# A change to a kernel

A Trainium2 kernel in raw Bass. Each change is traced through the code before it is run; then its result is given, and at the end why.

## The inputs

From the reference program:

~~~python
D_MODEL = 1024
BATCH = 1
SEQ = 256
DEPTH = 2
DN_HEAD_DIM = 128
DN_HEADS = D_MODEL // (2 * DN_HEAD_DIM)
DN_WIDTH = DN_HEADS * DN_HEAD_DIM
DN_CONV = 5
DN_CHUNK = 64
HG_EXPAND = 128
HG_HEAD_DIM = 128
HG_HEADS = D_MODEL // (2 * HG_HEAD_DIM)
HG_KEY_WIDTH = HG_HEADS * HG_EXPAND
HG_VAL_WIDTH = HG_HEADS * HG_HEAD_DIM
HG_CHUNK = 32
D_FF = 2816
FFN_CONV = 3
EPS = 1e-6
IN_SIZES = (3 * DN_WIDTH, DN_WIDTH, 2 * DN_HEADS, 2 * DN_HEADS,
            HG_KEY_WIDTH, HG_KEY_WIDTH, HG_KEY_WIDTH, HG_VAL_WIDTH, HG_VAL_WIDTH,
            D_MODEL, D_MODEL)
IN_COLS = 4 * DN_WIDTH + 4 * DN_HEADS + 3 * HG_KEY_WIDTH + 2 * HG_VAL_WIDTH + 2 * D_MODEL
HEAD_DIM = 64
N_HEADS = D_MODEL // HEAD_DIM
A_KV_HEADS = 4
CMP_BLOCK = 32
CMP_STRIDE = 16
CMP_HIDDEN = 256
SEL_BLOCK = 64
N_SELECT = 16
WINDOW_A = 512
QUERY_BLOCK = 128
B_KV_HEADS = 2
WINDOW_B = 128
N_A_LAYERS = max(1, DEPTH // 2)
CONV_WIDTH = 3
ROPE_THETA = 10000.0
NEG = -1e30
FORCE = 1e6
def setup_inputs(seed=0):
    out = dict(first_inputs(seed))
    for name, value in second_inputs(seed + 1).items():
        if name != "x":
            out[name + "_2"] = value
    return out
def setup_inputs(seed=0):
    import zlib
    import numpy as np
    out = dict(_drawn_inputs(seed))
    spreads = {}
    factors = {'dn_norm': 4.406,
     'hg_norm': 4.816,
     'ffn_conv_bias': 3.147,
     'norm_attn_2': 6.011,
     'norm_ffn_2': 2.77,
     'kv_norm_2': 8.0,
     'b_sinks_2': 9.368,
     'ffn_conv_b_2': 2.82,
     'final_norm_2': 8.061}
    for name, (base, spread) in spreads.items():
        noise = np.random.default_rng([zlib.crc32(name.encode()), seed]).standard_normal(out[name].shape)
        drawn = base * np.exp(spread * noise) if base else spread * noise
        out[name] = jnp.asarray(drawn.astype(out[name].dtype))
    for name, factor in factors.items():
        out[name] = (out[name] * factor).astype(out[name].dtype)
    return out
~~~

## The kernel

This version passes the check below. Parts that the changes do not touch are left out, as marked.

~~~python
import numpy as np
from contextlib import ExitStack
import concourse.bass as bass
from concourse import mybir
F = mybir.dt.float32
R = mybir.dt.float32r
U8 = mybir.dt.uint8
ALU = mybir.AluOpType
ACT = mybir.ActivationFunctionType
AX = mybir.AxisListType.X
NEG = -1e30
EPS = 1e-6
# ... lines 13 to 15 left out
def par_layout():
    at, n = {}, 0
    for name, w in [("mix_norm", 16), ("ffn_norm", 16), ("final_norm", 8), ("norm_attn_2", 16),
# ... lines 19 to 22 left out
        at[name] = n
# ... lines 24 to 37 left out
    def up(self, *key, of=None):
        self.n += self.by
        if key:
            self.value[key] = self.n
        if of is not None:
            of.append((self.h, self.n))
        return self.h, self.by
# ... lines 45 to 47 left out
        key = key if isinstance(key, tuple) else (key,)
# ... lines 49 to 60 left out
    def give(self, *key):
        self.free.append((self.bank[key], key))
# ... lines 63 to 68 left out
class Waits:
    def __init__(self, e):
        self.e, self.seen = e, {}
    def wait_ge(self, h, v):
        if v > self.seen.get(id(h), 0):
            self.seen[id(h)] = v
            self.e.wait_ge(h, v)
# ... lines 76 to 80 left out
def program(nc, a):
    P_AT, P_W = par_layout()
    ctx = ExitStack()
    with ctx:
        def sb(name, w, dt=F):
            return ctx.enter_context(nc.sbuf_tensor(name, [128, w], dt))
        def line(name, by=1):
            lines.append(Line(ctx.enter_context(nc.semaphore(name)), by))
            return lines[-1]
# ... lines 90 to 92 left out
        XH, XL = sb("XH", 2048, R), sb("XL", 2048, R)
        X = sb("X", 2048)
# ... lines 95 to 99 left out
        SM = sb("SM", 512)
        ONES = sb("ONES", 128)
        with nc.sbuf_tensor("SB", [128, 13312], F) as SB:
            pass
        sb("SB_low", 8704)
        XH2, XL2 = sb("XH2", 2048, R), sb("XL2", 2048, R)
        sb("SB_high", 512)
        with nc.sbuf_tensor("SA", [128, 11280], F) as SA:
# ... lines 108 to 114 stand in the diff
        s_mv = line("s_mv_loaded", 16)
        s_w2, s_cd, s_out = line("s_w2_loaded", 16), line("s_cd_loaded", 16), line("s_out_stored", 16)
        def par(name, i=0, n=1):
            return PR[:, P_AT[name] + i:P_AT[name] + i + n]
        def cn(name, w=128):
            return C[:, CN[name]:CN[name] + w]
        def fence(*key):
            return P[key], A[key], V[key]
# ... lines 123 to 126 left out
        WFN, rsT = SM[:, 236:244], SM[:, 244:246]
# ... lines 128 to 131 left out
        NORM = {"m0": ("mix_norm", 0), "m1": ("mix_norm", 8), "f0": ("ffn_norm", 0), "f1": ("ffn_norm", 8),
# ... lines 133 to 150 left out
            for c in range(4):
                plan.append((a[f"w_out{l}"][c], 2048))
        def ffn_plan(up, down):
            for c in range(11):
                plan.append((up[c], 2048))
                plan.append((up[11 + c], 2048))
            for c in range(11):
                plan.append((down[c], 2048))
# ... lines 159 to 165 stand in the diff
            else:
                plan.append((a["a_w_gl"], 8 * 48) if c == 10 else (a["a_w_in"][c], 2048))
        for c in range(4):
            plan.append((a["a_w_out"][c], 2048))
        ffn_plan(a["f2_in0"], a["f2_out0"])
        plan.append((a["b_w_kv"][0], 2048))
        for c in range(4):
            plan.append((a["b_w_q"][c], 2048))
# ... lines 174 to 196 left out
        it, hq = SA[:, 3072:4096], SA[:, 4096:5120]
# ... lines 198 to 259 left out
        KZ, VP = SA[:, 2048:6144], SA[:, 6144:9216]
# ... lines 261 to 269 left out
        hid = SB[:, 10240:10496].rearrange("p (n k g c) -> p n k g c", n=2, k=2, g=4)
# ... lines 271 to 273 left out
        KC = SB[:, 1024:1152]
        KCv = KC.rearrange("p (g r n) -> p g r n", g=4, r=2)
# ... lines 276 to 284 left out
        r1, n1, n2 = (SB[:, 3072 + 256 * i:3328 + 256 * i] for i in range(3))
# ... lines 286 to 291 left out
        def kz(g, r, wd):
            return KZ[:, (g * 2 + r) * 512:(g * 2 + r) * 512 + 512].rearrange("p (x n) -> p x n", x=2)[:, :, 0:wd]
        def kzs(g, r):
            return KZ[:, (g * 2 + r) * 256:(g * 2 + r) * 256 + 256]
        def v_blocks(x, n):
            return VP[:, x * 1536:x * 1536 + n * 192].rearrange("p (b r d) -> p b r d", b=n, r=3)
        def vz(block, r):
            at = block * 192 + (64 if r == 0 else 0)
            return VP[:, at:at + 128]
        def tensor(e):
            w = Waits(e)
# ... lines 303 to 312 left out
            def chunk():
                i = next(use)
                w.wait_ge(*A["w hi", i])
                w.wait_ge(*V["w lo", i])
                return i, half(WH, i), half(WL, i)
# ... lines 318 to 320 left out
            def feat(key, nk=8, st=None, width=256, xh=XH, xl=XL, xo=0, ready=x_halves, opens=None):
                i, wh, wl = chunk()
                for g in range(0, width // 128, 2):
                    p = bank(*key, g // 2)
                    for k in range(nk):
                        if k == 6 and opens is not None:
                            square_sum(opens)
                        x = slice((xo + k) * 256, (xo + k) * 256 + 256)
                        ready(st, xo + k)
                        for j in range(2):
                            s = slice(k * width + (g + j) * 128, k * width + (g + j) * 128 + 128)
                            o = p[:, j * 256:j * 256 + 256]
                            mm(o, wh[:, s], xh[:, x], k == 0 and j == 0, False)
                            mm(o, wh[:, s], xl[:, x], False, False)
                            last = mm(o, wl[:, s], xh[:, x], False, k == nk - 1)
                    last.then_inc(*P.up("ps", *key, g // 2))
                P.note("w", i)
# ... lines 338 to 345 left out
            def tokm(key, st):
                i, wh, wl = chunk()
                p = bank(*key)
                for j in range(2):
                    pairs = []
                    for k in range(8):
                        s, x = slice(k * 256, k * 256 + 256), slice(k * 256 + j * 128, k * 256 + j * 128 + 128)
                        pairs.append((XH[:, x], XL[:, x], wh[:, s], wl[:, s]))
                    last = tri(p[:, j * 256:j * 256 + 256], pairs, st)
                last.then_inc(*P.up("ps", *key))
                P.note("w", i)
# ... lines 357 to 372 left out
            def square_sum(st):
                p = bank("sq", st)
                w.wait_ge(*V["ones"])
                w.wait_ge(*V["sq sum", st, 3])
                mm(p[:, 0:256], ones, SQ[0][:, 0:256], True, False)
                last = mm(p[:, 0:256], ones, SQ[0][:, 256:512], False, True)
                if st == "n":
                    w.wait_ge(*V["sq sum", "n2", 3])
                    mm(p[:, 256:512], ones, SQ2[0][:, 0:256], False, False)
                    last = mm(p[:, 256:512], ones, SQ2[0][:, 256:512], False, True)
                last.then_inc(*P.up("ps", "sq", st))
                ps.give("sq", st)
            def rs_turned(st):
                p = bank(st, "rsT")
                w.wait_ge(*A["rs", st])
                for j in range(2):
                    last = tr(p[:, j * 16:j * 16 + 16], rs[0:16, j * 128:j * 128 + 128], k=16)
                last.then_inc(*P.up("ps", st, "rsT"))
                ps.give(st, "rsT")
            def project(st, after, nxt, xh, xl, xo=0):
                P.note("sq", nxt)
                for c in range(4):
                    feat((st, "out", c), st=after, xh=xh, xl=xl, xo=xo)
                    ps.give(st, "out", c, 0)
                P.note("f0", nxt)
            def mixer(l):
# ... lines 399 to 404 left out
                for c in range(6):
                    feat((st, "qkv", c), st=st, opens=None if c else st)
# ... lines 407 to 413 left out
                for c in range(2):
                    feat((st, "hq", c), st=st)
                    ps.give(st, "hq", c, 0)
                    if c == 0:
                        turned((st, "abT"), 16, abT, V["ab", st])
                        rs_turned(st)
                feat((st, "f", 0), st=st)
                ps.give(st, "abT")
                feat((st, "f", 1), st=st)
# ... lines 423 to 442 left out
                for h in range(4):
# ... lines 444 to 468 left out
                    if h < 2:
                        feat((st, "f", h + 2), st=st)
                    else:
                        tokm((st, "it", h - 2), st)
# ... lines 473 to 524 left out
                def zproj(c):
                    feat((st, "zp", c), st=st)
                    ps.give(st, "zp", c, 0)
                def gate(c):
                    feat((st, "gate", c), st=st)
# ... lines 530 to 608 left out
                def y_halves(_, k):
                    w.wait_ge(*A["y hi", st, k // 2])
                    w.wait_ge(*V["y lo", st, k // 2])
                for c in range(2):
                    feat((st, "bdn", c), 4, width=512, xh=INH, xl=INL, ready=y_halves)
                    for n in range(2):
                        ps.give(st, "bdn", c, n)
                    feat((st, "bhg", c), 4, width=512, xh=INH, xl=INL, xo=4, ready=y_halves)
# ... lines 617 to 619 left out
            def down(st, nxt):
                banks = [bank(st, "down", n) for n in range(4)]
                P.note("sq", nxt)
# ... lines 623 to 642 left out
                P.note("f0", nxt)
            def ffn(st, nxt):
                for c in range(11):
                    feat((st, "a", c), st=st, opens=None if c else st)
                    feat((st, "u", c), st=st)
                    ps.give(st, "a", c, 0)
                    ps.give(st, "u", c, 0)
                P.note("f0", st + "down")
                down(st, nxt)
            def rope_tile(key, src, plain, rot, n=256):
# ... lines 653 to 655 left out
                mm(p[:, 256:256 + n], rot, src, True, True).then_inc(*P.up("ps", *key))
# ... lines 657 to 661 left out
            def nsa():
# ... lines 663 to 671 left out
                def hidden(n, hf):
# ... lines 673 to 675 left out
                    p = ps[st, "hid", n]
# ... lines 677 to 679 left out
                    last.then_inc(*P.up("ps", st, "hid", n, hf))
                    P.note("w", i)
                    if hf:
                        ps.give(st, "hid", n)
                def hidden_turn(n):
                    p = bank(st, "hidT", n)
                    w.wait_ge(*A["hid", st, n])
# ... lines 687 to 692 left out
                    w.wait_ge(*A["k raw", n])
                    for g in range(4):
                        rope_tile((st, "rope k", n, g), kr[:, (g // 2) * 256:(g // 2) * 256 + 256],
                                  (d0, d1)[g % 2], (dr0, dr1)[g % 2])
                def q_chunk(c):
                    feat((st, "q", c), st=st)
                    ps.give(st, "q", c, 0)
                feat((st, "kc"), st=st, opens=st)
# ... lines 701 to 716 stand in the diff
                rope_k(1)
                narrow((st, "gl"), 48, st)
                hidden(1, 1)
                q_chunk(0)
                turned((st, "glT"), 48, glT, V["gl", st])
                ps.give(st, "glT")
                hidden_turn(0)
                hidden_turn(1)
                q_chunk(1)
                p = bank(st, "kcc")
                w.wait_ge(*s_w2["w2"])
# ... lines 728 to 749 left out
                P.note("fs", st)
                def cmp_scores():
                    p = bank(st, "cs")
                    w.wait_ge(*V["KC"])
                    w.wait_ge(*V["rope q", st, 7])
                    for j in range(2):
                        for i in range(8):
                            c = (j * 8 + i) * 32
                            last = mm(p[:, c:c + 32], Q[:, i * 256 + j * 128:i * 256 + j * 128 + 128],
                                      KC[:, i // 2 * 32:i // 2 * 32 + 32], c == 0, True)
# ... lines 760 to 766 left out
                                      PC[:, j * 256 + hf * 128:j * 256 + hf * 128 + 128])
                    last.then_inc(*P.up("ps", st, "pct"))
                    ps.give(st, "pct")
                def scores(h):
                    t_, r, g = h // 2, h % 2, h // 4
                    w.wait_ge(*V["rope q", st, t_])
                    for j in range(2):
                        wd = 128 * (j + 1)
# ... lines 775 to 781 stand in the diff
                            .then_inc(*P.up("ps", st, "sc", h, j))
                def turn(h):
                    pb = PBu[h % 3]
                    w.wait_ge(*V["weighed", st, h])
                    for j in range(2):
                        p, at = bank(st, "tu", h, j), 256 * j
                        for c in range(2 * (j + 1)):
                            last = tr(p[:, c * 128:c * 128 + 128], pb[:, at + c * 128:at + c * 128 + 128])
                        last.then_inc(*P.up("ps", st, "tu", h, j))
                    for j in range(2):
                        ps.give(st, "tu", h, j)
                def av(h):
                    t_, r, g = h // 2, h % 2, h // 4
                    pt = PTu[h % 2]
# ... lines 796 to 802 stand in the diff
                        for x in range(2):
                            for k in range(j + 1):
                                c = 256 * j + (x * (j + 1) + k) * 128
                                last = mm(o, vz(x * 8 + k * 4 + g, r), pt[:, c:c + 128], (r, j, x) == (0, 0, 0), False)
                    if r:
                        w.wait_ge(*V["VCp"])
                        w.wait_ge(*A["PcT"])
                        last = mm(p[:, 0:256], VCp[:, t_ * 128:t_ * 128 + 128], PcT[:, t_ // 4 * 256:t_ // 4 * 256 + 256], False, True)
                    last.then_inc(*P.up("ps", st, "av", h))
                    if r:
                        ps.give(st, "av", t_)
# ... lines 814 to 822 stand in the diff
                            cmp_scores()
                        if h == 4:
                            cmp_turn()
                    if 0 <= h - 2 < 16:
                        turn(h - 2)
                    if h < 16:
                        for j in range(2):
                            ps.give(st, "sc", h, j)
# ... lines 831 to 835 left out
            def swa():
                st = "s"
                feat((st, "kv"), st="sk", xh=XH2, xl=XL2, opens=st)
                ps.give(st, "kv", 0)
                def heads_kv():
                    w.wait_ge(*A["kv"])
                    p = bank(st, "kvT")
                    for j in range(2):
                        last = tr(p[:, j * 128:j * 128 + 128], kv[:, 256 + j * 128:384 + j * 128])
                    last.then_inc(*P.up("ps", st, "kvT"))
# ... lines 846 to 848 left out
                    ps.give(st, "kvT")
                def q_chunk(c):
                    feat((st, "q", c), st=st)
                    ps.give(st, "q", c, 0)
                q_chunk(0)
                rs_turned(st)
                heads_kv()
                q_chunk(1)
                rope_q(st, 0)
                P.note("fs", st)
# ... lines 859 to 865 stand in the diff
                        mm(p[:, 0:128], Q[:, t_ * 256:t_ * 256 + 128], k[:, 0:128], True, False)
                        mm(p[:, 128:384], Q[:, t_ * 256 + 128:t_ * 256 + 256], k, False, False)
                        mm(p[:, 128:256], id16, mp16, False, False)
                        mm(p[:, 0:512].rearrange("p (a b) -> p a b", a=2)[:, :, 0:128], id16,
                           mb16.unsqueeze(1).to_broadcast([128, 2, 128]), False, True).then_inc(*P.up("ps", st, "sc", t_, r))
                def turn(t_):
                    pb = PBu[t_ % 3]
                    w.wait_ge(*V["weighed", st, t_])
                    for r in range(2):
                        p = bank(st, "tu", t_, r)
                        for c in range(3):
                            last = tr(p[:, c * 128:c * 128 + 128], pb[:, r * 384 + c * 128:r * 384 + c * 128 + 128])
                        last.then_inc(*P.up("ps", st, "tu", t_, r))
                    for r in range(2):
                        ps.give(st, "tu", t_, r)
# ... lines 881 to 887 stand in the diff
                        mm(p[:, 0:256], vz(g, r), pt[:, 0:256], r == 0, False)
                        last = mm(p[:, 128:256], vz(2 + g, r), pt[:, 256:384], False, r == 1)
                    last.then_inc(*P.up("ps", st, "av", t_))
                    ps.give(st, "av", t_)
                for t_ in range(8 + 3):
                    if t_ < 8:
                        scores(t_)
# ... lines 895 to 906 left out
            P.note("sq", "m0")
            P.note("f0", "m0")
# ... lines 909 to 916 left out
        def scalar(e):
            w = Waits(e)
# ... lines 919 to 925 left out
            def waits(*pairs):
                for s in pairs:
                    w.wait_ge(*s)
# ... lines 929 to 938 left out
            def chunk():
                at["use"] += 1
                split_to(at["use"] + NWS - 1)
            def square(st, n, added):
                waits(added, *fence("sq", st))
                act(SQ[n], X[:, 512 * n:512 * n + 512], ACT.Square, "sq", st, n)
            def rms(st):
                waits(P["ps", "sq", st], V["eps"], V["nw", st])
                act(rs, ps["sq", st][:, 0:256], ACT.Ln, "ln", st, bias=eps, scale=1.0 / 1024, of=ps.out("sq", st))
                w.wait_ge(*A["ln", st])
                act(rs, rs, ACT.Exp, "rs", st, scale=-0.5)
            def upper(st, n, added, free):
                waits(added, *free)
                for k in (2 * n, 2 * n + 1):
                    s = slice(k * 256, k * 256 + 256)
                    e.mul(halves_of(st)[0][:, s], X[:, s], norm_gain(st, k)).then_inc(*A.up("x hi", st, k))
            def project(st, nxt, free):
                A.note("sq", nxt)
# ... lines 957 to 961 left out
                A.note("f0", nxt)
            def mixer(l):
                st = f"m{l}"
                f0 = fence("f0", st)
                rms(st)
                tables("silu_and_others")
                def finish(c):
                    waits(V["conv", st, c], *f0)
# ... lines 970 to 973 left out
                for c in range(6):
# ... lines 975 to 977 left out
                    waits(V["scaled", st, c], *f0)
# ... lines 979 to 1012 left out
                def logs(c):
# ... lines 1014 to 1016 left out
                    waits(A["f exp", st, c], *(f0 if c < 2 else [V["k out", st, c - 2]]))
# ... lines 1018 to 1031 left out
                for h in range(4):
# ... lines 1033 to 1046 left out
                    if h >= 2:
                        c = h - 2
                        waits(P["ps", st, "it", c], V["rsT", st])
                        for j in range(2):
                            e.mul(v3(it, 2)[:, j, c * 256:c * 256 + 256], v3(ps[st, "it", c][:, :], 2)[:, j], rsT[:, j:j + 1]) \
# ... lines 1052 to 1056 left out
                f2 = fence("f2", st)
# ... lines 1058 to 1123 left out
                f3 = fence("f3", st)
# ... lines 1125 to 1195 left out
            def down(st, nxt):
                A.note("sq", nxt)
                for c in range(9):
                    chunk()
                up = P["f0", st + "down"]
                for n in range(4):
# ... lines 1202 to 1206 left out
                    if nxt == "n":
                        waits(*fence("sq", nxt))
                        for k in (0, 1):
                            s = slice((2 * n + k) * 256, (2 * n + k) * 256 + 256)
                            act(SQ2[n][:, k * 256:k * 256 + 256], X[:, s], ACT.Square, "sq2", n,
                                scale=par("final_norm", 2 * n + k))
# ... lines 1213 to 1217 left out
                A.note("f0", nxt)
            def ffn1(l):
                st = f"f{l}"
                f0 = fence("f0", st)
                rms(st)
                tables("silu_and_others")
                def upper_in(c):
                    waits(V["in", st, c], *f0)
                    cp(INH[:, c * 512:c * 512 + 512], F1[c % 3][:, 512:1024], "in hi", st, c)
                for c in range(11):
                    chunk()
                    b, x, t = F1[c % 3], FR[c % 2], FT[c % 2]
                    waits(V["scaled", st, c, 0], *f0)
# ... lines 1231 to 1247 left out
            def ffn2(l):
                st = f"g{l}"
                f0 = fence("f0", st)
                rms(st)
                tables("silu_and_others")
                def upper_in(c):
                    waits(V["in", st, c], *f0)
                    cp(INH[:, c * 512:c * 512 + 512], F2[c % 3][:, 1024:1536], "in hi", st, c)
                for c in range(11):
                    chunk()
                    b, x, t = F2[c % 3], FR[c % 2], FT[c % 2]
                    for part in range(2):
                        waits(V["scaled", st, c, part], *f0)
# ... lines 1261 to 1278 left out
            def nsa():
                st = "n"
                f0 = fence("f0", st)
                waits(P["ps", "sq", st], *f0)
                act(n1, ps["sq", st][:, 0:256], ACT.Ln, "ln1", bias=eps, scale=1.0 / 1024, of=ps.out("sq", st))
                w.wait_ge(*A["ln1"])
                act(n2, n1, ACT.Exp, "r1 sq", scale=-1.0)
                act(r1, n1, ACT.Exp, "r1", scale=-0.5)
                w.wait_ge(*V["sq2 r1"])
# ... lines 1288 to 1292 left out
                chunk()
                def hidden(n, hf):
                    chunk()
                    if hf:
                        w.wait_ge(*P["ps", st, "hid", n, 1])
                        act(HID[n], ps[st, "hid", n][0:60, 0:256], ACT.Gelu_apprx_tanh, "hid", st, n, of=ps.out(st, "hid", n))
                def k_raw(n):
                    chunk()
# ... lines 1301 to 1308 stand in the diff
                hidden(1, 1)
                tables("exp_and_others")
                for c in range(4):
                    chunk()
                    w.wait_ge(*P["ps", st, "q", c, 0])
                    cp(RAWQ[:, c * 512:c * 512 + 512], ps[st, "q", c, 0][:, :], "q raw", st, c, of=ps.out(st, "q", c, 0))
                    if c == 0:
                        w.wait_ge(*P["ps", st, "glT"])
                        act(gl, v3(ps[st, "glT"][:, 0:96], 2), ACT.Exp, "gl exp", scale=-1.0, of=ps.out(st, "glT"))
                A.note("fs", st)
                fs = fence("fs", st)
# ... lines 1320 to 1326 stand in the diff
                    s, pb = stn[h % 3], PBu[h % 3]
                    waits(*fs)
                    if h > 2:
                        w.wait_ge(*P["ps", st, "tu", h - 3, 1])
                    for i, (j, x, at, wd) in enumerate(parts):
                        w.wait_ge(*V["max", st, h, j])
                        e.activation(pb[:, at:at + wd], ps[st, "sc", h, j][:, x * wd:x * wd + wd], ACT.Exp, bias=s[:, i:i + 1],
# ... lines 1334 to 1337 left out
                    for j in range(2):
                        w.wait_ge(*P["ps", st, "tu", h, j])
                        cp(PTu[h % 2][:, 256 * j:256 + 512 * j], ps[st, "tu", h, j][:, 0:256 + 256 * j], "pt", st, h, of=ps.out(st, "tu", h, j))
                def av(h):
                    t_ = h // 2
                    if h % 2:
                        w.wait_ge(*P["ps", st, "av", h])
# ... lines 1345 to 1352 stand in the diff
                        w.wait_ge(*V["pc in"])
                        o = PC.rearrange("p (h n) -> p h n", n=16)[:, :, 0:15]
                        act(o, o, ACT.Exp, "pc exp")
                    if h == 4:
                        w.wait_ge(*P["ps", st, "pct"])
                        cp(PcT, ps[st, "pct"][:, :], "PcT", of=ps.out(st, "pct"))
                    if 0 <= h - 2 < 16:
# ... lines 1360 to 1363 left out
                project("no", "g0", fs)
            def swa():
                st = "s"
                f0 = fence("f0", st)
                rms(st)
                chunk()
                waits(P["ps", st, "kv", 0], *f0)
# ... lines 1371 to 1377 stand in the diff
                    chunk()
                    w.wait_ge(*P["ps", st, "q", c, 0])
                    cp(RAWQ[:, c * 512:c * 512 + 512], ps[st, "q", c, 0][:, :], "q raw", st, c, of=ps.out(st, "q", c, 0))
                q_raw(0)
                heads_kv()
                tables("exp_and_others")
                q_raw(1)
                A.note("fs", st)
                fs = fence("fs", st)
                def soft(t_):
                    s, pb = sts[t_ % 3], PBu[t_ % 3]
                    waits(*fs)
# ... lines 1390 to 1420 left out
                project("so", "g1", fs)
            w.wait_ge(*s_par["par"])
            tables("natural_log_exp_and_others")
            A.note("sq", "m0")
# ... lines 1425 to 1429 left out
            A.note("f0", "m0")
# ... lines 1431 to 1438 left out
        def vector(e):
            w = Waits(e)
# ... lines 1441 to 1452 left out
            def waits(*pairs):
                for s in pairs:
                    w.wait_ge(*s)
# ... lines 1456 to 1465 left out
            def chunk(n=1):
                for _ in range(n):
                    at["use"] += 1
                    split_to(at["use"] + NWS - 2)
            def lower(st, n):
                xh, xl = halves_of(st)
                for k in (2 * n, 2 * n + 1):
                    s = slice(k * 256, k * 256 + 256)
                    w.wait_ge(*A["x hi", st, k])
                    stt(xl[:, s], X[:, s], norm_gain(st, k), xh[:, s].bitcast(F), ALU.mult, ALU.subtract, "x lo", st, k)
            def squares(st, n, tiles=SQ, name=None, key="sq"):
# ... lines 1477 to 1479 left out
                w.wait_ge(*A[(key, st, n) if key == "sq" else (key, n)])
                if n > 1:
                    w.wait_ge(*V["sq sum", name, n - 1])
                tt(tiles[0], tiles[0], tiles[n], ALU.add, "sq sum", name, n)
            def added(st, n, bank, half_=False):
                s = slice(n * 512, n * 512 + 512)
                w.wait_ge(*P["ps", *bank])
                if half_:
                    stt(X[:, s], ps[bank][:, :], 0.5, X[:, s], ALU.mult, ALU.add, "x", st, n, of=ps.out(*bank))
                else:
                    tt(X[:, s], X[:, s], ps[bank][:, :], ALU.add, "x", st, n, of=ps.out(*bank))
            def project(st, nxt, half_=False):
                V.note("sq", nxt)
# ... lines 1493 to 1498 left out
                V.note("f0", nxt)
# ... lines 1500 to 1502 left out
            def turn_rs(st, by):
                w.wait_ge(*P["ps", st, "rsT"])
                ts(rsT, ps[st, "rsT"][:, 0:32].rearrange("p (j n) -> p j n", j=2)[:, :, 0], by, None, ALU.mult, None, "rsT", st,
                   of=ps.out(st, "rsT"))
# ... lines 1507 to 1535 left out
            def mixer(l):
                st = f"m{l}"
                f0 = fence("f0", st)
                waits(A["rs", st], *f0)
# ... lines 1540 to 1562 left out
                for c in range(2):
                    chunk()
                    scaled(hq[:, c * 512:c * 512 + 512], (st, "hq", c, 0), "hq", st, c)
                    if c == 0:
                        turn_rs(st, 128.0 ** -0.5)
# ... lines 1568 to 1571 left out
                def forget(c):
                    E_ = HT[c % 2][0]
                    waits(P["ps", st, "f", c, 0], *(f0 if c < 2 else [V["k out", st, c - 2]]))
# ... lines 1575 to 1599 left out
                waits(P["ps", st, "abT"], *f0)
# ... lines 1601 to 1619 left out
                waits(V["g", st], *f0, *(P["ps", st, "l2", n] for n in range(4)))
# ... lines 1621 to 1652 left out
                f2 = fence("f2", st)
# ... lines 1654 to 1754 left out
                f3 = fence("f3", st)
# ... lines 1756 to 1818 left out
            def down(st, nxt):
                V.note("sq", nxt)
# ... lines 1821 to 1835 left out
                V.note("f0", nxt)
# ... lines 1837 to 1845 left out
            def ffn1(l):
                st = f"f{l}"
                waits(A["rs", st], *fence("f0", st))
# ... lines 1849 to 1877 left out
            def ffn2(l):
                st = f"g{l}"
                waits(A["rs", st], *fence("f0", st))
# ... lines 1881 to 1912 left out
            def scale_x(st, wname, factors, out):
                for k in range(8):
                    s = slice(k * 256, k * 256 + 256)
                    stt(out[:, s], X[:, s], par(wname, k), factors, ALU.mult, ALU.mult, "x", st, k // 2)
            def rope_q(st, c):
                for i in (2 * c, 2 * c + 1):
# ... lines 1919 to 1923 left out
                    tt(tmp, ps[key][:, 256:512], SINq, ALU.mult, "q rot", st, i, of=ps.out(*key))
                    tt(Q[:, s], RAWQ[:, s], COSq, ALU.mult, "q rot", st, i)
                    w.wait_ge(*V["q rot", st, i])
                    tt(Q[:, s], Q[:, s], tmp, ALU.add, "rope q", st, i)
            def rope_k(bank, out, i, *key):
                p, tmp, a_ = ps[bank], TMP[:, (i % 2) * 256:(i % 2) * 256 + 256], KA[:, (i % 2) * 256:(i % 2) * 256 + 256]
                w.wait_ge(*P["ps", *bank])
                tt(tmp, p[:, 256:512], SINr, ALU.mult, "k rot", *key, of=ps.out(*bank))
                tt(a_, p[:, 0:256], COSr, ALU.mult, "k rot", *key, of=ps.out(*bank))
                w.wait_ge(*V["k rot", *key])
                for r in range(2):
                    h = slice(64 * r, 64 * r + 64)
                    tt(out[r][h], a_[h], tmp[h], ALU.add, *key)
            def angles(st):
                waits(A["rs", st], *fence("f0", st))
                tt(COSr, COS, rs, ALU.mult, "angles", st)
# ... lines 1940 to 1949 stand in the diff
                tt(n2, n2, ps["sq", st][:, 256:512], ALU.mult, "sq2 r1", of=ps.out("sq", st))
                waits(A["ln2"], A["ln1"])
                tt(n1, n1, n2, ALU.add, "ln sum")
# ... lines 1953 to 1966 stand in the diff
                        w.wait_ge(*P["ps", st, "cx", n, g])
                        pv = ps[st, "cx", n, g][:, 0:256].rearrange("p (i q) -> p q i", q=16)
                        tt(cxv[n][0:64, :, g * 15:g * 15 + 15], pv[0:64, :, 0:15], pe[0:64], ALU.add, of=ps.out(st, "cx", n, g))
                        tt(cxv[n][64:128, :, g * 15:g * 15 + 15], pv[64:128, :, 1:16], pe[64:128], ALU.add, "cx", st, n,
                           of=ps.out(st, "cx", n, g))
                def hidden_turn(n):
                    w.wait_ge(*P["ps", st, "hidT", n])
                    cp(hid[:, n, :, :, 0:15], ps[st, "hidT", n][:, 0:120].rearrange("p (k g c) -> p k g c", k=2, g=4), "hidT", n,
                       of=ps.out(st, "hidT", n))
                def keys(n):
                    for g in range(4):
                        if n or g:
                            w.wait_ge(*V["rope k", n if g else 0, g - 1 if g else 3])
                        rope_k((st, "rope k", n, g), [kz(g, r, 256)[:, n] for r in range(2)], g, "rope k", n, g)
# ... lines 1981 to 1990 stand in the diff
                w.wait_ge(*V["rope k", 1, 3])
                e.memset(PC, 0.0).then_inc(*V.up("PC 0"))
                chunk()
# ... lines 1994 to 2008 stand in the diff
                for kt in range(2):
                    for hf in range(2):
                        cp(hidE[:, (2 * kt + hf) * 128:(2 * kt + hf) * 128 + 128].rearrange("p (g r c) -> p g r c", g=2, r=4),
                           hid[:, 1, kt, 2 * hf:2 * hf + 2].unsqueeze(2).to_broadcast([128, 2, 4, 16]), "hidE")
                chunk()
                w.wait_ge(*P["ps", st, "kcc"])
                cp(kcr, ps[st, "kcc"][:, 0:64], "kcr", of=ps.out(st, "kcc"))
                w.wait_ge(*V["rope k", 1, 3])
                rope_q(st, 0)
                waits(P["ps", st, "vcc"], s_mv["mv"], A["r1"])
                for hf in range(2):
                    tt(VCp[:, hf * 512:hf * 512 + 512].rearrange("p (t c) -> p t c", t=4),
                       ps[st, "vcc"][:, hf * 128:hf * 128 + 128].unsqueeze(1).to_broadcast([128, 4, 128]),
                       MV.rearrange("p (t c) -> p t c", t=4), ALU.mult, "VCp", of=ps.out(st, "vcc"))
                chunk()
                cc = C[:, CN_CC:CN_CC + 15].unsqueeze(1).to_broadcast([128, 4, 15])
                cs = C[:, CN_CS:CN_CS + 15].unsqueeze(1).to_broadcast([128, 4, 15])
                w.wait_ge(*P["ps", st, "kcrot"])
# ... lines 2027 to 2033 stand in the diff
                rope_q(st, 1)
                chunk()
                rope_q(st, 2)
                V.note("fs", st)
                fs = fence("fs", st)
                def cmp_soft(part):
                    o4 = pcv[:, :, :, 0:15]
# ... lines 2041 to 2063 left out
                def tops(h):
# ... lines 2065 to 2067 left out
                    for j in range(2):
                        wd = 128 * (j + 1)
                        waits(P["ps", st, "sc", h, j], *fs)
# ... lines 2071 to 2078 left out
                    w.wait_ge(*V["inv g", st, h])
                    for i, (j, x, at_, wd) in enumerate(parts):
                        ts(pb[:, at_:at_ + wd], pb[:, at_:at_ + wd], s[:, 8 + i:9 + i], None, ALU.mult, None, "weighed", st, h)
                def av(h):
                    t_ = h // 2
                    if h % 2:
                        s = slice(t_ * 256, t_ * 256 + 256)
                        w.wait_ge(*A["o hi", st, t_])
# ... lines 2087 to 2093 stand in the diff
                    if h < 16:
                        tops(h)
                    if 2 <= h < 4:
                        cmp_soft(h - 2)
                    if 0 <= h - 1 < 16:
                        weigh(h - 1)
                    if h >= 3:
                        av(h - 3)
                project("no", "g0")
# ... lines 2103 to 2116 stand in the diff
                w.wait_ge(*V["rope ks", 1])
                rope_q(st, 0)
                V.note("fs", st)
                fs = fence("fs", st)
                def tops(t_):
                    s = sts[t_ % 3]
                    if t_ > 2:
                        w.wait_ge(*V["weighed", st, t_ - 3])
                    for r in range(2):
                        p = ps[st, "sc", t_, r]
                        waits(P["ps", st, "sc", t_, r], *fs)
# ... lines 2128 to 2168 left out
            tt(WFN, par("final_norm", 0, 8), par("norm_attn_2", 0, 8), ALU.mult, "wfn")
            V.note("sq", "m0")
# ... lines 2171 to 2176 left out
            V.note("f0", "m0")
# ... lines 2178 to 2186 left out
            scale_x("fin2", "final_norm_2", rs, dst)
        def sync(e):
            w = Waits(e)
# ... lines 2190 to 2201 left out
            for n in range(4):
                e.dma_start(X[:, 512 * n:512 * n + 512], a["xt"][:, 512 * n:512 * n + 512]).then_inc(*s_x[n].up("x"))
# ... lines 2204 to 2207 left out
            for i in range(2, len(plan)):
                if i in CD_LOADS:
                    st = CD_LOADS[i]
                    for s in fence("f0", st):
                        w.wait_ge(*s)
                    e.dma_start(CD, a["cd"]).then_inc(*s_cd.up(st))
                    if st == "n":
                        e.dma_start(W2, a["cmp_w2"]).then_inc(*s_w2.up("w2"))
                        e.dma_start(MV, a["mv"]).then_inc(*s_mv.up("mv"))
                load(i)
# ... lines 2218 to 2224 stand in the diff
        for s in lines:
            s.restart()
        block = ctx.enter_context(nc.Block())
        @block.sync
        def _(e):
            sync(e)
        @block.tensor
        def _(e):
            tensor(e)
        @block.scalar
        def _(e):
            scalar(e)
# ... lines 2237 to 2242 stand in the diff
    s, t = p[:, None], p[None, :]
    cn = np.zeros((128, CN_W), f)
    def put(name, m):
        cn[:, CN[name]:CN[name] + 128] = m
    put("ident", s == t)
    put("TU", s <= t)
    put("TL", s >= t)
    put("MF", np.where(s <= t, 0, NEG))
# ... lines 2251 to 2254 left out
    rot = (s == swap[None, :]).astype(f)
    put("ROT", rot)
# ... lines 2257 to 2269 left out
    mk = np.zeros((128, 3, 7, 128), f)
    for lv in range(7):
        b = 2 << lv
        same = s // b == t // b
# ... lines 2274 to 2284 left out
def layout(i):
# ... lines 2286 to 2292 left out
    a["par"] = np.ascontiguousarray(np.concatenate([
        fm(i["mix_norm"]), fm(i["ffn_norm"]), fm(i["final_norm"]), fm(i["norm_attn_2"]), fm(i["norm_ffn_2"]),
# ... lines 2295 to 2318 left out
    w1 = i["a_cmp_w1_2"][0].reshape(2, 2, 2, 8, 64, 256)
    a["cmp_w1"] = np.ascontiguousarray(w1.transpose(0, 2, 1, 4, 3, 5)).reshape(4, 128, 2048)
    w2 = i["a_cmp_w2_2"][0].reshape(2, 2, 128, 64)
    w2 = np.stack([w2, w2], axis=3)
    a["cmp_w2"] = np.ascontiguousarray(w2.transpose(2, 0, 1, 3, 4)).reshape(128, 512)
# ... lines 2324 to 2336 left out
~~~

## The check

Each version is built for the chip and then run in the instruction-level simulator with its race detector on. The run must end, and the outputs must be finite and agree with the reference within bounds. A version can fail by a data race, a semaphore race, a deadlock, NaN or inf, wrong values, a read of memory that it has not written, or a refusal by the build. The simulator fills memory that was never written with NaN and refuses most reads of bytes that still belong to an earlier tile. The race detector takes semaphore waits and drains, with what follows from them, as order. Queue order serves between TensorE's matmuls and transposes, except in the row-tile case below; on another engine it does not order a compute instruction's write after an earlier compute instruction's read, whatever the distance. It also counts as data races, when nothing orders them, two engines on one PSUM bank and 32-partition quadrant, reads included; two matmuls from different row tiles of one tiling mode into one bank and quadrant; and two Pool instructions in which different Q7 cores both read or both write the same 16 partitions, the cores being counted from each operand's start partition. A wait on an engine's compute instruction covers its earlier compute instructions. Most reads of SBUF or PSUM bytes last written under another tensor's name are refused, padding included.

## Change 1, to the kernel above

~~~diff
--- before.py
+++ after.py
@@ -108,7 +108,7 @@
             pass
         INH, INL = sb("INH", 22 * 256, R), sb("INL", 22 * 256, R)
         ps = Banks([ctx.enter_context(nc.psum_tensor(f"PS{i}", [128, 512], F)) for i in range(8)])
-        P, A, V = line("s_pe_group_done"), line("s_act_done"), line("s_dve_done")
+        P, A, V, G = (line(f"s_{name}_done") for name in ("pe_group", "act", "dve", "pool"))
         s_x = [line(f"s_x_loaded{i}", 16) for i in range(4)]
         s_par, s_cn, s_mk = line("s_par_loaded", 16), line("s_cn_loaded", 16), line("s_mk_loaded", 16)
         s_raw = [line(f"s_raw_loaded{i}", 16) for i in range(NRAW)]
@@ -159,7 +159,7 @@
         for l in range(2):
             mix_plan(l)
             ffn_plan(a[f"w_up{l}"], a[f"w_down{l}"])
-        for c in [4, 5, 6, "w0", 8, "w1", "w2", 10, "w3", 0, 1, 2, 3, 7, 9]:
+        for c in [4, 5, 6, 8, "w0", "w1", "w2", 10, "w3", 0, 1, 2, 3, 7, 9]:
             if c in ("w0", "w1", "w2", "w3"):
                 as_is.add(len(plan))
                 plan.append((a["cmp_w1"][int(c[1])], 2048))
@@ -701,16 +701,16 @@
                 ps.give(st, "kc", 0)
                 feat((st, "vc"), st=st)
                 ps.give(st, "vc", 0)
-                rs_turned(st)
                 for n in range(2):
                     bank(st, "hid", n)
                 feat((st, "k", 0), st=st)
                 ps.give(st, "k", 0, 0)
                 cmp_in(0, kc_raw, V["kc raw"])
+                feat((st, "k", 1), st=st)
+                ps.give(st, "k", 1, 0)
                 cmp_in(1, vc_raw, V["vc raw"])
                 hidden(0, 0)
-                feat((st, "k", 1), st=st)
-                ps.give(st, "k", 1, 0)
+                rs_turned(st)
                 rope_k(0)
                 hidden(0, 1)
                 hidden(1, 0)
@@ -775,7 +775,7 @@
                         p = bank(st, "sc", h, j)
                         w.wait_ge(*V["rope k", 0, g])
                         w.wait_ge(*V["rope k", 1, g])
-                        w.wait_ge(*V["KZ 0", st])
+                        w.wait_ge(*G["KZ 0", st])
                         o = v3(p[:, 0:2 * wd], 2)
                         mm(o, Q[:, t_ * 256 + j * 128:t_ * 256 + j * 128 + 128], kz(g, r, wd), True, False)
                         mm(o[:, :, wd - 128:wd], id16, mb16.unsqueeze(1).to_broadcast([128, 2, 128]), False, True) \
@@ -796,7 +796,7 @@
                     p = bank(st, "av", t_) if r == 0 else ps[st, "av", t_]
                     w.wait_ge(*A["v", 0])
                     w.wait_ge(*A["v", 1])
-                    w.wait_ge(*V["VP 0", st])
+                    w.wait_ge(*G["VP 0", st])
                     w.wait_ge(*A["pt", st, h])
                     for j in range(2):
                         o = p[:, j * 128:j * 128 + 128]
@@ -814,9 +814,9 @@
                 for h in range(16 + 3):
                     if h < 16:
                         scores(h)
-                        if h < 2:
-                            tokm((st, "v", h), st)
-                            ps.give(st, "v", h)
+                        if 1 <= h < 3:
+                            tokm((st, "v", h - 1), st)
+                            ps.give(st, "v", h - 1)
                         if h == 0:
                             rope_q(st, 3)
                         if h == 1:
@@ -859,7 +859,7 @@
                 def scores(t_):
                     w.wait_ge(*V["rope q", st, t_])
                     w.wait_ge(*V["rope ks", 1])
-                    w.wait_ge(*V["KZ 0", st])
+                    w.wait_ge(*G["KZ 0", st])
                     for r in range(2):
                         p, g = bank(st, "sc", t_, r), t_ // 4
                         k = kzs(g, r)
@@ -881,7 +881,7 @@
                 def av(t_):
                     p, g = bank(st, "av", t_), t_ // 4
                     w.wait_ge(*A["vs"])
-                    w.wait_ge(*V["VP 0", st])
+                    w.wait_ge(*G["VP 0", st])
                     w.wait_ge(*A["pt", st, t_])
                     for r in range(2):
                         pt = PTu[t_ % 2][:, r * 384:r * 384 + 384]
@@ -1301,8 +1301,8 @@
                     w.wait_ge(*P["ps", st, "k", n, 0])
                     cp((ks_raw, kw_raw)[n], ps[st, "k", n, 0][:, :], "k raw", n, of=ps.out(st, "k", n, 0))
                 k_raw(0)
+                k_raw(1)
                 hidden(0, 0)
-                k_raw(1)
                 hidden(0, 1)
                 hidden(1, 0)
                 chunk()
@@ -1320,7 +1320,7 @@
                 def values(x):
                     chunk()
                     pv = ps[st, "v", x][:, :].rearrange("p (j g d) -> p j g d", j=2, g=4)
-                    waits(P["ps", st, "v", x], V["rsT", st], V["VP 0", st], *fs)
+                    waits(P["ps", st, "v", x], V["rsT", st], G["VP 0", st], *fs)
                     for j in range(2):
                         e.mul(v_blocks(x, 8)[:, 4 * j:4 * j + 4, 1], pv[:, j], rsT[:, j:j + 1]).then_inc(*A.up("v", x, of=ps.out(st, "v", x)))
                 def soft(h):
@@ -1345,8 +1345,8 @@
                         cp(XH2[:, t_ * 256:t_ * 256 + 256], ps[st, "av", t_][:, 0:256], "o hi", st, t_, of=ps.out(st, "av", t_))
                         A.note("x hi", "no", t_)
                 for h in range(16 + 3):
-                    if h < 2:
-                        values(h)
+                    if 1 <= h < 3:
+                        values(h - 1)
                     if h < 16:
                         soft(h)
                     if h == 3:
@@ -1371,7 +1371,7 @@
                 cp(kv, ps[st, "kv", 0][:, :], "kv", of=ps.out(st, "kv", 0))
                 def heads_kv():
                     pv = ps[st, "kvT"][:, 0:256].rearrange("p (j g d) -> p j g d", j=2, g=2)
-                    waits(P["ps", st, "kvT"], V["rsT", st], V["VP 0", st])
+                    waits(P["ps", st, "kvT"], V["rsT", st], G["VP 0", st])
                     for j in range(2):
                         e.mul(v_blocks(0, 4)[:, 2 * j:2 * j + 2, 1], pv[:, j], rsT[:, j:j + 1]).then_inc(*A.up("vs", of=ps.out(st, "kvT")))
                 def q_raw(c):
@@ -1940,10 +1940,6 @@
                 tt(SINr, SIN, rs, ALU.mult, "angles", st)
                 stt(COSq, COS, 0.125, rs, ALU.mult, ALU.mult, "angles", st)
                 stt(SINq, SIN, 0.125, rs, ALU.mult, ALU.mult, "angles", st)
-            def no_keys(st, n):
-                k = KZ[:, 0:4 * n].rearrange("p (g r n) -> p g r n", r=2, n=n // (2 if n > 512 else 1))
-                for r in range(2):
-                    e.memset(k[64 - 64 * r:128 - 64 * r, :, r], 0.0).then_inc(*V.up("KZ 0", st))
             def nsa():
                 st = "n"
                 waits(A["r1 sq"], *fence("f0", st))
@@ -1953,14 +1949,8 @@
                 angles(st)
                 chunk()
                 scaled(kc_raw, (st, "kc", 0), "kc raw")
-                no_keys(st, 1024)
                 chunk()
                 scaled(vc_raw, (st, "vc", 0), "vc raw")
-                turn_rs(st, 1.0)
-                w.wait_ge(*A["r1"])
-                scale_x("fin1", "final_norm", r1, X)
-                e.memset(KC, 0.0).then_inc(*V.up("KC 0"))
-                e.memset(SB[:, 10240:10496], 0.0).then_inc(*V.up("hid 0"))
                 def cmp_in(n):
                     pe = par("pe_k" if n == 0 else "pe_v", 0, 16).unsqueeze(2).to_broadcast([128, 16, 15])
                     for g in range(4):
@@ -1981,10 +1971,13 @@
                 w.wait_ge(*V["angles", st])
                 chunk()
                 cmp_in(0)
+                chunk()
                 cmp_in(1)
                 chunk()
-                chunk()
-                w.wait_ge(*V["KZ 0", st])
+                w.wait_ge(*A["r1"])
+                scale_x("fin1", "final_norm", r1, X)
+                turn_rs(st, 1.0)
+                w.wait_ge(*G["KZ 0", st])
                 keys(0)
                 chunk(2)
                 keys(1)
@@ -1994,15 +1987,12 @@
                 w.wait_ge(*P["ps", st, "gl"])
                 tt(glT, ps[st, "gl"][0:48, 0:256], rs[0:48, :], ALU.mult, "gl", st, of=ps.out(st, "gl"))
                 chunk()
-                w.wait_ge(*P["ps", st, "hid", 1, 1])
-                for r in (0, 2):
-                    e.memset(VP[:, :].rearrange("p (b r d) -> p b r d", r=3, d=64)[:, :, r], 0.0).then_inc(*V.up("VP 0", st))
                 chunk()
                 w.wait_ge(*A["gl exp"])
                 ts(gl, gl, 1.0, None, ALU.add, None, "gl den")
                 w.wait_ge(*V["gl den"])
                 e.reciprocal(gl, gl).then_inc(*V.up("gl"))
-                w.wait_ge(*V["hid 0"])
+                w.wait_ge(*G["hid 0"])
                 hidden_turn(0)
                 hidden_turn(1)
                 w.wait_ge(*V["hidT", 1])
@@ -2027,7 +2017,7 @@
                 tt(v3(tmpc, 4)[:, :, 0:15], v3(ps[st, "kcrot"][:, 0:64], 4)[:, :, 0:15], cs, ALU.mult, "kc rot", of=ps.out(st, "kcrot"))
                 w.wait_ge(*V["kcr"])
                 tt(v3(KCc, 4)[:, :, 0:15], v3(kcr, 4)[:, :, 0:15], cc, ALU.mult, "kc rot")
-                waits(V["kc rot"], V["KC 0"])
+                waits(V["kc rot"], G["KC 0"])
                 for r_ in range(2):
                     h = slice(64 * r_, 64 * r_ + 64)
                     tt(KCv[h, :, r_, 0:15], v3(KCc, 4)[h, :, 0:15], v3(tmpc, 4)[h, :, 0:15], ALU.add, "KC")
@@ -2087,7 +2077,7 @@
                         low(XL2[:, s], ps[st, "av", t_][:, 0:256], XH2[:, s], "o lo", st, t_, of=ps.out(st, "av", t_))
                         V.note("x lo", "no", t_)
                 for h in range(16 + 3):
-                    if h < 2:
+                    if 1 <= h < 3:
                         chunk()
                     if h == 1:
                         rope_q(st, 3)
@@ -2103,14 +2093,11 @@
             def swa():
                 st = "s"
                 angles(st)
-                no_keys(st, 256)
-                for r in (0, 2):
-                    e.memset(v_blocks(0, 4)[:, :, r], 0.0).then_inc(*V.up("VP 0", st))
                 ts(nsink, par("sinks", 0, 16), -1.0, None, ALU.mult, None, "nsink")
                 chunk()
                 chunk()
                 turn_rs(st, 1.0)
-                waits(V["angles", st], V["KZ 0", st])
+                waits(V["angles", st], G["KZ 0", st])
                 for g in range(2):
                     rope_k((st, "rope k", g), [kzs(g, r) for r in range(2)], g, "rope ks", g)
                 chunk()
@@ -2218,7 +2205,29 @@
             w.wait_ge(*V["x", "fin2", 3])
             e.dma_start(a["out"], dst).then_inc(*s_out.up("out"))
             w.wait_ge(*s_out["out"])
-        for count in (tensor, scalar, vector, sync):
+        def gpsimd(e):
+            w = Waits(e)
+            def zeros(out, *key):
+                e.memset(out, 0.0).then_inc(*G.up(*key))
+                w.wait_ge(*G[key])
+            def no_keys(st, n):
+                k = KZ[:, 0:4 * n].rearrange("p (g r n) -> p g r n", r=2, n=n // (2 if n > 512 else 1))
+                for r in range(2):
+                    zeros(k[64 - 64 * r:128 - 64 * r, :, r], "KZ 0", st)
+            for s in (*fence("f0", "n"), P["ps", "sq", "n"]):
+                w.wait_ge(*s)
+            zeros(SB[:, 10240:10496], "hid 0")
+            zeros(KC, "KC 0")
+            no_keys("n", 1024)
+            w.wait_ge(*P["ps", "n", "hid", 1, 1])
+            for r in (0, 2):
+                zeros(VP[:, :].rearrange("p (b r d) -> p b r d", r=3, d=64)[:, :, r], "VP 0", "n")
+            for s in fence("f0", "s"):
+                w.wait_ge(*s)
+            no_keys("s", 256)
+            for r in (0, 2):
+                zeros(v_blocks(0, 4)[:, :, r], "VP 0", "s")
+        for count in (tensor, scalar, vector, gpsimd, sync):
             count(Blank())
         ps.dry = False
         ps.restart()
@@ -2237,6 +2246,9 @@
         @block.vector
         def _(e):
             vector(e)
+        @block.gpsimd
+        def _(e):
+            gpsimd(e)
 def constants():
     p = np.arange(128)
     f = np.float32
~~~

### Trace

1. The hunks in order.
- Semaphores: a fourth line `G` (`s_pool_done`), step 1.
- Weight plan: chunk 8 moves ahead of `"w0"`.
- Tensor `nsa`: `feat((st, "k", 1))` moves between the two `cmp_in`; `rs_turned` moves behind `hidden(0, 0)`; PSUM bank order changes.
- Tensor `scores`, `av` (both stages): waits on `KZ 0`, `VP 0` go from `V` to `G`.
- Tensor loop: `tokm((st, "v", h - 1))` at h = 1, 2.
- Scalar: `k_raw(1)` before `hidden(0, 0)`; `values`, `heads_kv` use `G["VP 0", st]`; `values(h - 1)` at h = 1, 2.
- Vector: all memsets of `KZ`, `KC`, `SB[:, 10240:10496]`, `VP` removed; `scale_x("fin1", ...)` and `turn_rs` move behind `cmp_in(1)`; chunks reordered; waits on `G`.
- New `gpsimd` stream with those memsets, in the dry count and in the block.

2. Chunk order. Tensor uses: kc, vc, k0, k1, hid(0,0), hid(0,1), hid(1,0), gl, hid(1,1), q0 to q3, v0, v1. Plan: 4, 5, 6, 8, w0, w1, w2, 10, w3, 0, 1, 2, 3, 7, 9. Both have 15 entries and k1 pairs with 8, w0 with hid(0,0). Scalar: `k_raw(0)`, `k_raw(1)`, `hidden(0, 0)` each call `chunk()` once, same order. Vector: two `chunk()` calls between `cmp_in(0)` and `keys(0)` before and after; in the loop two calls, now at h = 1, 2. The counts agree on all three engines.

3. Pool legality. Every operand is SBUF float32: `KZ = SA[:, 2048:6144]`, `VP = SA[:, 6144:9216]`, `KC = SB[:, 1024:1152]`, `SB[:, 10240:10496]`. For n = 1024, `KZ[:, 0:4096]` splits with `n=512`, r = 2, g = 4; r = 0 zeroes partitions 64:128, r = 1 partitions 0:64. For n = 256: 1024 columns, g = 2. These are the shapes the vector stream used, under the same tensor names. No PSUM operand reaches the engine that the Trainium skill's page "PSUM — Partial Sum Buffer" bars from it.

4. Pool against Pool. The Trainium skill's "GPSIMD Engine Reference" warns that consecutive Pool instructions are no barrier between Q7 cores. Counted from the start partition, `k[64:128]` puts core 0 on partitions 64 to 79, where `zeros(KC, ...)` has core 4. `zeros` ends in `w.wait_ge(*G[key])`, so each memset completes before the next is issued. Values of `G`: `hid 0` 1, `KC 0` 2, `KZ 0, n` 3 then 4, `VP 0, n` 5 then 6, `KZ 0, s` 7 then 8, `VP 0, s` 9 then 10. Does the inner wait ask for a later value? `up` sets `self.value[key] = self.n` at each call, so after the r = 0 memset `G[key]` is 3, just produced. Other streams read the last value (4, 6, 8, 10), which covers both halves. One incrementer, rising values: no semaphore race.

5. First four zeroings against older users of `SA`/`SB`. The old vector memsets stood behind `waits(A["r1 sq"], *fence("f0", st))` and the read of `ps["sq", st]`. Pool waits `fence("f0", "n")` and `P["ps", "sq", "n"]`. Why the second? Tensor `down` notes `f0` after its last matmul; `square_sum("n")` comes after that note, so `P["ps", "sq", "n"]` also covers tensor's reads of `SQ[0]` and `SQ2[0]`. Among what is no longer covered: scalar `n1`, `n2`, `r1` at `SB[:, 3072:3840]`, disjoint from 1024:1152 and 10240:10496, and vector's `angles` and `kc raw`. The addresses of `kc_raw`, `COSr` and the like are left out. Later writers: `hidden_turn` behind `G["hid 0"]`, the `KCv` add behind `G["KC 0"]`, `keys(0)` behind `G["KZ 0", st]`; tensor's `V["KC"]` inherits value 2.

6. `VP 0, n`. The old memsets followed `w.wait_ge(*P["ps", st, "hid", 1, 1])`; Pool keeps that wait. Does it still cover earlier users of `SA[:, 6144:9216]`? On tensor, `hidden(1, 1)` follows `cmp_in`, `rope_k(0)`, `rope_k(1)` (which wait `A["k raw", n]`) and `narrow`. The bodies of tensor `cmp_in` and `hidden`, with the wait on `V["cx", ...]`, are left out, as are the addresses of `cxv`. Vector `keys` writes `kz(...)` inside `KZ`, up to column 6144, not `VP`. Scalar `values` writes r = 1 behind `G["VP 0", st]` and `fs`; tensor `av` waits value 6. Vector never waits on 6 directly, but `A["o hi", st, t_]` follows `P["ps", st, "av", h]`, which follows it.

7. Removed vector waits. `P["ps", st, "hid", 1, 1]` left the vector stream. The next printed wait is `A["gl exp"]`, behind `P["ps", st, "glT"]`, issued on tensor after `hidden(1, 1)` and `q_chunk(0)`. A wait on an engine's compute instruction covers its earlier compute instructions, so the order returns two lines later.

8. Moved `scale_x("fin1", ...)`: it rewrites `X` in place. On scalar the earlier readers are `upper` and squares for "n"; `A["r1"]` comes after them. It now precedes `keys(0)`; later readers reach it through `fs`, since `V.note("fs", st)` comes afterwards. Key `("x", "fin1", k // 2)` is unchanged.

9. Moved `rs_turned`. Tensor: `rs_turned` needs `A["rs", st]`, and vector `turn_rs` needs `P["ps", st, "rsT"]`. Is there a cycle? Tensor `hidden(0, 0)` needs vector `cmp_in(0)` and the w0 chunk; vector reaches `turn_rs` after `cmp_in(1)`, which needs only tensor `cmp_in(1)`. Scalar `k_raw(1)` needs `P["ps", st, "k", 1, 0]`, produced before `hidden(0, 0)`. Tensor `rope_k(0)` makes banks that vector `keys(0)` reads after `turn_rs`, matching tensor's order. `rsT` readers wait `V["rsT", st]`. With `hid 0` and `hid 1` held, six banks rotate; each is released by a consumer earlier in its stream than any dependence on later tensor work. The `Banks` body is left out.

10. Loop by hand. h = 0: tensor `scores(0)`, `rope_q(st, 3)`; scalar `soft(0)`; vector `tops(0)`. h = 1: tensor `scores(1)`, `tokm(v, 0)`, `cmp_scores`; scalar `values(0)` then `soft(1)`; vector `chunk()`, `rope_q(st, 3)`, `tops(1)`, `weigh(0)`. `values(0)` needs v0, G = 6 (from `hid 1, 1`, long past) and `rsT`. h = 2: `scores(2)`, `tokm(v, 1)`, `turn(0)`; `turn(0)` needs `weighed 0`, from vector's `weigh(0)` behind `soft(0)`. h = 3: `av(0)` needs `A["v", 1]`, produced at scalar h = 2. h = 18: only `av(15)`. No wait points backwards.

11. Stage "s". Pool waits `fence("f0", "s")`, as `angles` did before the old memsets; nsa's use of `KZ` and `VP` lies before it. `rope_k` writes partitions `64r:64r+64` of `kzs(g, r)` behind G = 8; `heads_kv` writes r = 1 behind G = 10. Tensor `scores` and `av` wait 8 and 10. Every write of Pool has a waiting reader.

12. Weighing. No printed line gives an unordered pair, a cycle, or a read before its writer. What remains open is the aliasing of `SA`/`SB` views in left-out lines. The riskiest new access is the Pool memset of `VP` for "n", which now runs beside vector's `keys`; `w.wait_ge(*P["ps", "n", "hid", 1, 1])` closes it before, `G["VP 0", st]` after. The forecast is a pass.

Verdict before the run: it passes the check (chance of passing: 66 in 100).

### Result

The version passed the check. It also gave the right result on a Trainium2 chip.

## Why change 1 passed

A near version failed with a data race:

~~~text
RaceCondition: Serialization hazard (Pool instruction with Q7 core 4 writing SBUF partitions 64-79 then Pool instruction with Q7 core 0 writing SBUF partitions 64-79): the earlier instruction is Pool instruction #6 and engine Pool is only synchronized with Pool instructions through #4 when the current instruction issues; two Q7 cores both reading, or both writing, the same 16 SBUF partitions at the same time can corrupt data and hang the Pool engine (seen on trn2 hardware). Make the Pool engine wait for the earlier instruction's completion before it issues the current one.
Earlier instruction:
[cut]
~~~

From that version to this one:

~~~diff
--- before.py
+++ after.py
@@ -2210,4 +2210,5 @@
             def zeros(out, *key):
                 e.memset(out, 0.0).then_inc(*G.up(*key))
+                w.wait_ge(*G[key])
             def no_keys(st, n):
                 k = KZ[:, 0:4 * n].rearrange("p (g r n) -> p g r n", r=2, n=n // (2 if n > 512 else 1))
~~~

The weakest place is the new `gpsimd` stream, where memsets with different start partitions follow each other. The deciding rule is in the check; its ground is in the Trainium skill's "GPSIMD Engine Reference": consecutive Pool instructions are no barrier between Q7 cores, so the memsets that collide need a wait or an explicit drain between them. The check adds that cores are counted from each operand's start partition and that two writers of the same 16 partitions count as a race; it names partitions only, so different columns do not exempt a pair.

`zeros(KC, "KC 0")` starts at partition 0, so core 4 writes partitions 64-79. The next memset, `k[64 - 64 * r:128 - 64 * r, :, r]` at r = 0, starts at partition 64, so core 0 writes them. The message names cores 4 then 0 on partitions 64-79; this pair is likely the one meant, as the instruction text is cut. `w.wait_ge(*G[key])` in `zeros`, absent in the near version, holds the r = 0 memset until `G` reaches 2.

The skill page warns of a stale read after another core's write. That two writers count as a race is in the check; that they can corrupt data or hang the engine, as seen on trn2, comes from the message. The original kernel issued these memsets on the vector engine, where no Q7 cores are involved. The near version on a chip: not run.

The trace in hindsight. Step 4 decided it: it placed core 4 of `zeros(KC, ...)` and core 0 of `k[64:128]` on partitions 64 to 79, as the message does, and closed the pair with `w.wait_ge(*G[key])`. Its `G` values 1 to 10 and the 15 plan entries of step 2 recount correctly. Steps 5 and 6 rested on left-out addresses of `SA`/`SB` views, step 9 on the left-out `Banks` body, step 8 on left-out scalar lines. The pass settles the aliasing and bank-rotation doubts for the checker; the chip run separately gave the right result.

To carry over. When memsets move to GpSimd and neighbouring ones start at different partitions (0, then 64), count Q7 cores from each operand's start partition and, where different cores write the same 16 partitions, check that a wait for the earlier one's completion or an explicit drain lies between them, even when the columns are disjoint.
